# A change to a kernel

A Trainium2 kernel in Tile. Each change is traced through the code before it is run; then its result is given, and at the end why.

## The inputs

From the reference program:

~~~python
D_MODEL = 1024
BATCH = 1
SEQ = 1024
DEPTH = 2
CHUNK = 64
EPS = 1e-6
GMLP_BLOCK = 128
A_HEADS = 4
A_WIDTH = D_MODEL // 2
A_HEAD_DIM = A_WIDTH // A_HEADS
POOL_WINDOWS = (2, 4, 8, 16)
B_GROUPS = len(POOL_WINDOWS)
B_WIDTH = D_MODEL // 2
B_GROUP_DIM = B_WIDTH // B_GROUPS
AB_IN_WIDTH = 2 * A_WIDTH + B_WIDTH
AB_OUT_WIDTH = A_WIDTH + B_WIDTH
RWKV_HEAD_DIM = 64
RWKV_HEADS = D_MODEL // RWKV_HEAD_DIM
DECAY_RANK = max(32, round(1.8 * D_MODEL ** 0.5 / 32) * 32)
AAA_RANK = max(32, round(1.8 * D_MODEL ** 0.5 / 32) * 32)
MV_RANK = max(32, round(1.3 * D_MODEL ** 0.5 / 32) * 32)
GATE_RANK = max(32, round(0.6 * D_MODEL ** 0.8 / 32) * 32)
GN_EPS = 64e-5
FFN_HIDDEN = ((8 * D_MODEL // 3 + 255) // 256) * 256
N_EVEN = (DEPTH + 1) // 2
N_ODD = DEPTH // 2
kernel_name = "hybrid_gmlp_pool_rwkv7_stream_encoder"
~~~

The reference program's inputs, by name, type and shape:

~~~text
x: float32 [1, 1024, 1024]
mix_norm: float32 [2, 1024]
ffn_norm: float32 [2, 1024]
final_norm: float32 [1024]
ab_w_in: float32 [1, 1024, 1536]
ab_w_out: float32 [1, 1024, 1024]
sgu_gain: float32 [1, 512]
sgu_w_s: float32 [1, 4, 128, 128]
sgu_bias: float32 [1, 4, 128]
pool_w: float32 [1, 4, 128, 128]
pool_scale: float32 [1, 512]
rwkv_mu: float32 [1, 6, 1024]
rwkv_w_r: float32 [1, 1024, 1024]
rwkv_w_k: float32 [1, 1024, 1024]
rwkv_w_v: float32 [1, 1024, 1024]
rwkv_w_o: float32 [1, 1024, 1024]
rwkv_w0: float32 [1, 1024]
rwkv_w1: float32 [1, 1024, 64]
rwkv_w2: float32 [1, 64, 1024]
rwkv_a0: float32 [1, 1024]
rwkv_a1: float32 [1, 1024, 64]
rwkv_a2: float32 [1, 64, 1024]
rwkv_g1: float32 [1, 1024, 160]
rwkv_g2: float32 [1, 160, 1024]
rwkv_k_k: float32 [1, 1024]
rwkv_k_a: float32 [1, 1024]
rwkv_r_k: float32 [1, 16, 64]
rwkv_ln_w: float32 [1, 1024]
rwkv_ln_b: float32 [1, 1024]
rwkv_v0: float32 [0, 1024]
rwkv_v1: float32 [0, 1024, 32]
rwkv_v2: float32 [0, 32, 1024]
ffn_w_gate: float32 [2, 1024, 2816]
ffn_w_up: float32 [2, 1024, 2816]
ffn_w_down: float32 [2, 2816, 1024]
~~~

## The kernel

This version passes the check below. Parts that the changes do not touch are left out, as marked.

~~~python
import math
from contextlib import ExitStack
import concourse.bass as bass
import concourse.tile as tile
from concourse import mybir
from concourse.masks import make_identity
from concourse._compat import with_exitstack
F32 = mybir.dt.float32
F32R = mybir.dt.float32r
AF = mybir.ActivationFunctionType
ALU = mybir.AluOpType
PSUM = bass.MemoryType.PSUM
DRAM = bass.MemoryType.DRAM
P = 128
D = 1024
T = 1024
KT = D // P
HT = 512
NF = 2816 // P
EPS = 1e-6
GN_EPS = 64e-5
DEC = math.exp(-0.5)
WINS = (2, 4, 8, 16)
STOP = None
RATIO = 1.2
N0B = 1
N1A = 6
# ... lines 28 to 35 left out
):
    nc = tc.nc
    act, dve, pool, pe, sp = nc.scalar, nc.vector, nc.gpsimd, nc.tensor, nc.sync
    x = x.flatten_outer_dims()
    out = out.flatten_outer_dims()
    def open_pool(**kw):
        es = ExitStack()
        return es.enter_context(tc.tile_pool(reuse_waits="tile", **kw)), es
    def bc(ap, shape):
        return ap.to_broadcast(shape)
    const = ctx.enter_context(tc.tile_pool(name="const", bufs=1, side="left"))
    wst = ctx.enter_context(tc.tile_pool(name="wst", bufs=3, side="left"))
    dram = ctx.enter_context(tc.tile_pool(name="dram", bufs=1, space=DRAM))
    ident = const.tile([P, P], F32, name="ident")
    make_identity(nc, ident)
    ones = const.tile([P, P], F32, name="ones")
    pool.memset(ones, 1.0)
    onesd = const.tile([P, 1], F32, name="onesd")
    pool.memset(onesd, 1.0 / D)
    mhalf = const.tile([P, 16], F32, name="mhalf")
    pool.memset(mhalf, -0.5)
    C_MIX, C_FFN, C_MU, C_W0, C_A0, C_KK, C_KA, C_RK, C_LNB = 0, 16, 32, 80, 88, 96, 104, 112, 120
    vec = const.tile([P, P], F32, name="vec")
    vec2 = const.tile([P, 8], F32, name="vec2")
    omv = const.tile([P, P], F32, name="omv")
    hfv = const.tile([P, 16], F32, name="hfv")
    def col(c):
        return vec[:, c : c + 1]
    plan, raws, ready, pos = [], {}, {}, [0]
    acts, dests = set(), {}
    def push(key, parts, view=lambda t: t, dest=None):
        plan.append((key, parts, view, dest))
    def load_at(i):
        if i >= len(plan) or i in raws or (plan[i][0][0] in acts and plan[i][0][0] not in dests):
            return
        raw = wst.tile([P, D], F32, tag="raw", name="raw")
        for dst, src in plan[i][1]:
            act.dma_start(dst(raw), src)
        raws[i] = raw
    def whl():
        return wst.tile([P, D], F32R, tag="whi", name="whi"), wst.tile([P, D], F32R, tag="wlo", name="wlo")
    def split_at(i):
# ... lines 78 to 82 left out
        key, _, view, dest = plan[i]
        raw = raws[i]
# ... lines 85 to 87 left out
        hi, lo = (dest or whl)()
        split(view(raw), view(hi), view(lo))
        ready[i] = hi, lo
    def take(key):
        i = pos[0]
        assert plan[i][0] == key, (plan[i][0], key)
        pos[0] += 1
        split_at(i)
        load_at(i + 1)
        if i + 1 in raws:
            load_at(i + 2)
        if plan[i][3] != "raw":
            split_at(i + 1)
        return ready.pop(i)
    def split(src, hi, lo, eng=None):
        act.activation(hi, src, AF.Copy)
        (eng or dve).tensor_tensor(out=lo, in0=src, in1=hi.bitcast(F32), op=ALU.subtract)
    def colblk(w, m, n=P):
        return [(
            lambda raw: raw.rearrange("p (k m) -> p k m", m=P)[:, :, :n],
            w[:, m : m + n].rearrange("(k p) m -> p k m", p=P),
        )]
    def rowblk(w, r0, n=P):
        return [(lambda raw: raw[:n], w[r0 : r0 + n, :])]
    def kpair(w, kp, c0):
        return [(
            lambda raw: raw.rearrange("p (k m) -> p k m", k=2),
            w[kp * 256 : (kp + 1) * 256, c0 : c0 + 512].rearrange("(k p) m -> p k m", p=P),
        )]
    def v3(t):
        return t.rearrange("p (k m) -> p k m", m=P)
    w_in, w_out_ = ab_w_in[0], ab_w_out[0]
    ORD_Z = [11, 10, 9, 8]
    for h in range(2):
        for kp in range(4):
# ... lines 123 to 128 left out
    GROUPS = [list(range(a, min(a + 3, 18))) for a in range(0, 18, 3)] + [[18, 19], [20, 21]]
    def ffn_events(groups):
        for gi, g in enumerate(groups):
            for f in g:
                if gi == 0 or f != g[0]:
                    yield "g", f
                yield "u", f
            if gi + 1 < len(groups):
                yield "g", groups[gi + 1][0]
            yield "d", g
    def push_ffn(l, h, groups=GROUPS):
        for kind, f in ffn_events(groups):
            if kind == "g":
                push(("g", l, h, f), colblk(ffn_w_gate[l], f * P))
            elif kind == "u":
                push(("u", l, h, f), colblk(ffn_w_up[l], f * P))
            else:
                for ff in f:
                    push(("d", l, h, ff), rowblk(ffn_w_down[l], ff * P), dest=lambda: dests["d"]())
    def push_proj(h):
        push(("wa1", h), [
            (lambda raw: v3(raw)[:, :, 0:64], rwkv_w1[0].rearrange("(k p) m -> p k m", p=P)),
            (lambda raw: v3(raw)[:, :, 64:128], rwkv_a1[0].rearrange("(k p) m -> p k m", p=P)),
        ], dest="raw")
        push(("wa2", h), [(lambda raw: raw[0:64], rwkv_w2[0]), (lambda raw: raw[64:128], rwkv_a2[0])],
             dest=lambda: dests["wa2"]())
        push(("g1", h), colblk(rwkv_g1[0], 0))
        push(("g1b", h), colblk(rwkv_g1[0], 128, 32), lambda t: v3(t)[:, :, :32])
        push(("g2", h), rowblk(rwkv_g2[0], 0))
        push(("g2b", h), rowblk(rwkv_g2[0], 128, 32), lambda t: t[:32])
        for m in range(8):
            push(("k", h, m), colblk(rwkv_w_k[0], m * P))
            push(("r", h, m), colblk(rwkv_w_r[0], m * P))
        for cb in range(2):
            for kp in range(4):
                push(("v", h, cb, kp), kpair(rwkv_w_v[0], kp, cb * 512))
    def push_act(key, src):
        acts.add(key)
        for i in range(4):
            push((key, i), [(lambda raw: raw.rearrange("p (k t) -> p k t", k=2), src[:, 2 * i : 2 * i + 2, :])],
                 dest=lambda i=i: dests[key](i))
    def push_o(h):
        push_act(("y", h), y_d[h])
        for m in range(8):
            push(("o", h, m), colblk(rwkv_w_o[0], m * P))
    G0B = GROUPS[:N0B], GROUPS[N0B:]
    G1A = GROUPS[:N1A], GROUPS[N1A:]
    y_d = [dram.tile([P, KT, HT], F32, name=f"y_d{h}") for h in range(2)]
    n0_d = dram.tile([P, KT, HT], F32, name="n0_d")
    n1_d = dram.tile([P, KT, HT], F32, name="n1_d")
    push_ffn(0, 0)
    push_ffn(0, 1, G0B[0])
    push_proj(0)
    push_act("n0", n0_d)
    push_ffn(0, 1, G0B[1])
    push_o(0)
    push_proj(1)
    push_act("n1", n1_d)
    push_ffn(1, 0, G1A[0])
    push_o(1)
    push_ffn(1, 0, G1A[1])
    push_ffn(1, 1)
    nt = ctx.enter_context(tc.tile_pool(name="nt", bufs=1, side="left"))
    ha_pool, ha_es = open_pool(name="ha", bufs=1, side="left")
    hb_pool, hb_es = open_pool(name="hb", bufs=1, side="left")
    hB = hb_pool.tile([P, KT, HT], F32, name="hB")
    hA = ha_pool.tile([P, KT, HT], F32, name="hA")
    H = [hA, hB]
    h_d = {(h, i): dram.tile([P, KT, HT], F32, name=f"h_d{h}{i}") for h in range(2) for i in range(2)}
    psum = {}
    def open_psum(name, tags):
        es = ExitStack()
        pl = es.enter_context(tc.tile_pool(name=name, bufs=1, space=PSUM, reuse_waits="tile"))
        psum["pool"], psum["tags"] = pl, tags
        return es
    def pst(tag):
        t, n = psum["tags"][tag]
        return psum["pool"].tile([P, HT], F32, tag=t, bufs=n, name=t)
    def mmt():
        return pst("mm")
    def auxt():
        return pst("aux")
    DENSE = {"mm": ("mm", 5), "aux": ("aux", 3)}
    MIXED = {"mm": ("mm", 3), "aux": ("sm", 3), "sm": ("sm", 3)}
    PROJ = {"mm": ("mm", 3), "aux": ("aux", 4), "bo": ("bo", 1)}
    ps_es = open_psum("psd0", DENSE)
    def hsl(h):
        return slice(h * HT, (h + 1) * HT)
    def mm3(o, whi, wlo, xhi, xlo, first, last):
        pe.matmul(o, whi, xhi, start=first, stop=False)
        pe.matmul(o, whi, xlo, start=False, stop=False)
        pe.matmul(o, wlo, xhi, start=False, stop=last)
    def rsqrt(t):
        pool.tensor_tensor(out=t, in0=t, in1=mhalf[:, : t.shape[1]], op=ALU.pow)
    def norm_scale(h):
        acc = nt.tile([P, HT], F32, tag="nacc", bufs=1, name="nacc")
        act.activation(acc, H[h][:, 0, :], AF.Square)
        for k in range(1, KT):
            sq = nt.tile([P, HT], F32, tag="nsq", bufs=2, name="nsq")
# ... lines 228 to 232 left out
        rs = nt.tile([P, 4], F32, tag="nrs", bufs=1, name="nrs")
        dve.tensor_scalar(out=rs, in0=st[:, 0:4], scalar1=EPS, scalar2=None, op0=ALU.add)
        rsqrt(rs)
        dg = nt.tile([P, 4, P], F32, tag="nsq", bufs=2, name="ndg")
# ... lines 237 to 242 left out
    def act_tiles(pool_):
        return [pool_.tile([P, KT, HT], F32R, tag=t, name=t) for t in ("ahi", "alo")]
    def norm_split(h, c0, pool_=None, spill=None):
        b = norm_scale(h)
        if pool_ is not None:
            hi, lo = act_tiles(pool_)
        for k in range(KT):
            hn = nt.tile([P, HT], F32, tag="nsq", bufs=2, name="hn")
            dve.scalar_tensor_tensor(
                out=hn, in0=H[h][:, k, :], scalar=col(c0 + k), in1=b, op0=ALU.mult, op1=ALU.mult
            )
            if pool_ is not None:
                split(hn, hi[:, k, :], lo[:, k, :])
            if spill is not None:
                sp.dma_start(spill[:, k, :], hn)
        return (hi, lo) if pool_ is not None else None
    def stream_act(key, pool_):
        tiles = act_tiles(pool_)
        dests[key] = lambda i: [t[:, 2 * i : 2 * i + 2, :].rearrange("p k t -> p (k t)") for t in tiles]
        for i in range(4):
            take((key, i))
        return tiles
    def dense(o, whi, wlo, xhi, xlo):
        wh, wl = v3(whi), v3(wlo)
        for k in range(KT):
            mm3(o, wh[:, k, :], wl[:, k, :], xhi[:, k, :], xlo[:, k, :], k == 0, k == KT - 1)
    def residual(m, h, o):
        dve.tensor_tensor(out=H[h][:, m, :], in0=H[h][:, m, :], in1=o, op=ALU.add)
    for tt in range(8):
        xt = wst.tile([P, D], F32, tag="raw", name="xt")
# ... lines 273 to 284 left out
        if tt == 0:
            vrow = wst.tile([P, D], F32, tag="raw", name="vrow")
            vl = vrow[:, :P]
            def ld(c, src, n):
                act.dma_start(vl[c : c + n], src)
            ld(C_MIX, mix_norm.rearrange("l (k p) -> (l k) p", p=P), 16)
# ... lines 291 to 310 left out
    actp, actp_es = open_pool(name="act0", bufs=2, side="right")
    l0, l0_es = open_pool(name="l0", bufs=1, side="right")
    wsT = l0.tile([P, 4, P], F32, name="wsT")
    pw = l0.tile([P, 4, P], F32, name="pw")
    bsb = l0.tile([P, 4, P], F32, name="bsb")
    ws = wst.tile([P, D], F32, tag="raw", name="ws")
# ... lines 317 to 324 left out
    tcnt = l0.tile([P, 16], F32, name="tcnt")
# ... lines 326 to 328 left out
    hn = [norm_split(h, C_MIX, actp) for h in range(2)]
    vt = [l0.tile([P, HT], F32, tag="vz", bufs=8, name="vt") for _ in range(8)]
    vss = l0.tile([P, 8], F32, name="vss")
    for h in range(2):
        ops = [mmt() for _ in range(4)]
        for kp in range(4):
# ... lines 335 to 344 left out
        for j in range(4):
            act.activation(vt[h * 4 + j], ops[j], AF.Gelu)
            sq = nt.tile([P, HT], F32, tag="nsq", bufs=2, name="vsq")
# ... lines 348 to 354 left out
    mx = l0.tile([P, 4, T], F32, name="mx")
# ... lines 356 to 369 left out
    for m in ORD_Z:
# ... lines 371 to 373 left out
        prev = None
        for h in range(2):
            zq = l0.tile([P, HT], F32, tag="vz", bufs=8, name="zq")
# ... lines 377 to 379 left out
            zp = l0.tile([P, 16 + HT], F32, tag="zp", bufs=3, name="zp")
# ... lines 381 to 387 left out
            while w < win:
                n = l0.tile([P, 16 + HT], F32, tag="zw", bufs=2, name="zw")
# ... lines 390 to 404 left out
    for m in range(4):
        whi, wlo = take(("in", m))
        for h in range(2):
            o = mmt()
            dense(o, whi, wlo, *hn[h])
            u = l0.tile([P, HT], F32, tag="u", bufs=2, name="u")
            act.activation(u, o, AF.Gelu)
            dve.tensor_tensor(out=mx[:, m, hsl(h)], in0=mx[:, m, hsl(h)], in1=u, op=ALU.mult)
    ys = []
    for h in range(2):
        hi = actp.tile([P, KT, HT], F32R, tag="ahi", name="yhi")
        lo = actp.tile([P, KT, HT], F32R, tag="alo", name="ylo")
# ... lines 417 to 421 left out
    KORD = (4, 5, 6, 7, 0, 1, 2, 3)
    def out_block(w, xs, h, m, kord):
        wh, wl = v3(w[0]), v3(w[1])
        o = mmt()
        for i, k in enumerate(kord):
            mm3(o, wh[:, k, :], wl[:, k, :], xs[0][:, k, :], xs[1][:, k, :], i == 0, i == KT - 1)
        residual(m, h, o)
# ... lines 429 to 433 left out
    def dump(h):
        for j in range(4):
            tt = h * 4 + j
            for q in range(2):
                o = auxt()
                for jj in range(4):
                    pe.transpose(o[:, jj * P : (jj + 1) * P], H[h][:, q * 4 + jj, j * P : (j + 1) * P], ident)
                ot = wst.tile([P, D], F32, tag="raw", name="ot")
                dve.tensor_copy(ot[:, :512], o)
                sp.dma_start(out[tt * P : (tt + 1) * P, q * 512 : (q + 1) * 512], ot[:, :512])
    def fin_all():
        for e in pools[::-1]:
            e.close()
# ... lines 447 to 451 left out
    def ffn(l, h, hn, fp, groups=GROUPS):
        dests["d"] = lambda: (fp.tile([P, D], F32R, tag="wdhi", bufs=3, name="wdhi"),
                              fp.tile([P, D], F32R, tag="wdlo", bufs=3, name="wdlo"))
        sg, hid = {}, {}
        for kind, f in ffn_events(groups):
            if kind == "g":
                wg = take(("g", l, h, f))
                o = mmt()
                dense(o, *wg, *hn)
                sg[f] = fp.tile([P, HT], F32, tag="sg", bufs=2, name="sg")
                act.activation(sg[f], o, AF.Silu)
                yield
            elif kind == "u":
                wu = take(("u", l, h, f))
                o = mmt()
                dense(o, *wu, *hn)
                s = sg.pop(f)
                dve.tensor_tensor(out=s, in0=s, in1=o, op=ALU.mult)
                hi = fp.tile([P, HT], F32R, tag="hidhi", bufs=3, name="hidhi")
                lo = fp.tile([P, HT], F32R, tag="hidlo", bufs=3, name="hidlo")
                act.activation(hi, s, AF.Copy)
                dve.tensor_tensor(out=lo, in0=s, in1=hi.bitcast(F32), op=ALU.subtract)
                hid[f] = (hi, lo)
                yield
            else:
                wd = {}
                for ff in f:
                    wd[ff] = take(("d", l, h, ff))
                for m in range(KT):
                    o = mmt()
                    ms = slice(m * P, (m + 1) * P)
                    for i, ff in enumerate(f):
                        mm3(o, wd[ff][0][:, ms], wd[ff][1][:, ms], *hid[ff], i == 0, i == len(f) - 1)
                    residual(m, h, o)
                    yield
    def drive(dense_gen, side_gen=None, ratio=1.0):
        due = 0.0
        for _ in dense_gen:
            due += ratio
            while side_gen is not None and due >= 1.0:
                due -= 1.0
                if next(side_gen, "end") == "end":
                    side_gen = None
        if side_gen is not None:
            for _ in side_gen:
                pass
    NCH = T // 64
    ar_d = [dram.tile([8, P, 8, 2, 64], F32, name=f"ar_d{h}") for h in range(2)]
    bk_d = [dram.tile([8, P, 8, 2, 64], F32, name=f"bk_d{h}") for h in range(2)]
    v_d = [dram.tile([HT, D], F32, name=f"v_d{h}") for h in range(2)]
    g_d = [dram.tile([P, KT, HT], F32, name=f"g_d{h}") for h in range(2)]
    x1_d = [dram.tile([8, 2, 32, 8, 32], F32, name=f"x1_d{h}") for h in range(2)]
    xt_d = [dram.tile([8, 2, 2, 32, 8, 32], F32, name=f"xt_d{h}") for h in range(2)]
    at_d = [dram.tile([8, P, HT], F32, name=f"at_d{h}") for h in range(2)]
    pct = const.tile([P, NCH, 8], F32, name="pct")
    bon = const.tile([P, 8, 16], F32, name="bon")
    hlast = const.tile([P, KT, 1], F32, name="hlast")
    def c64(t):
        return t.rearrange("p (c t) -> p c t", t=64)
    def dense2(o, whi, wlo, xs, n=P):
        wh, wl = v3(whi), v3(wlo)
        for k in range(KT):
            mm3(o, wh[:, k, :n], wl[:, k, :n], xs[k][0], xs[k][1], k == 0, k == KT - 1)
    def sigm(dst, th):
        pool.tensor_scalar(out=dst, in0=th, scalar1=0.5, scalar2=0.5, op0=ALU.mult, op1=ALU.add)
    def project(h, last_h_pool):
        ep, ep_es = open_pool(name=f"ep{h}", bufs=1, side="right")
        np_, np_es = open_pool(name=f"np{h}", bufs=1, side="right")
        def tmp(tag, bufs=1, shape=None, dt=F32):
            return ep.tile(shape or [P, HT], dt, tag=tag, bufs=bufs, name=tag)
        hn1 = np_.tile([P, KT, 1 + HT], F32, name="hn1")
# ... lines 523 to 531 left out
        if h == 0:
            pool.tensor_copy(hlast, hn1[:, :, HT : HT + 1])
        if h == 0:
            sp.dma_start(h_d[0, 0], H[0])
        else:
            sp.dma_start(h_d[1, 1], H[1])
        last_h_pool.close()
        rp, rp_es = open_pool(name=f"rp{h}", bufs=1, side="right")
        def xpair():
            return (rp.tile([P, HT + 2], F32R, tag="xhi", bufs=16, name="xhi"),
                    rp.tile([P, HT + 2], F32R, tag="xlo", bufs=16, name="xlo"))
        w2 = tmp("w2hi", 1, [P, D], F32R), tmp("w2lo", 1, [P, D], F32R)
        w2hi, w2lo = w2
        dests["wa2"] = lambda: w2
        raw = take(("wa1", h))
# ... lines 547 to 558 left out
        for k in range(KT):
            xh, xl = xpair()
            split(hn1[:, k, :], xh[:, : 1 + HT], xl[:, : 1 + HT], pool if k % 2 else dve)
            for (wh, wl), c0 in ((wcur, 1), (wprv, 0)):
                sl = slice(c0, c0 + HT)
# ... lines 564 to 570 left out
        def mix(i):
            res = []
            for k in range(KT):
                c = C_MU + 8 * i + k
                t = tmp("mixt", 2)
                act.activation(t, hn1[:, k, 1:], AF.Identity, scale=omv[:, c : c + 1])
                dve.scalar_tensor_tensor(
                    out=t, in0=hn1[:, k, 0:HT], scalar=col(c), in1=t, op0=ALU.mult, op1=ALU.add
                )
                hi, lo = xpair()
                split(t, hi[:, :HT], lo[:, :HT], pool if k % 2 else dve)
                res.append((hi[:, :HT], lo[:, :HT]))
            return res
# ... lines 584 to 591 left out
        xs = mix(5)
# ... lines 593 to 605 left out
        for m in range(KT):
# ... lines 607 to 611 left out
            act.activation(t, o, AF.Copy)
            sp.dma_start(g_d[h][:, m, :], t)
        xk = mix(2)
        xr = mix(0)
        bo = pst("bo")
        iats, prev = {}, None
        def interact(p, ar, bk):
            oa = auxt()
            for c in range(8):
                for r in range(2):
                    pe.matmul(
                        oa[rows[r], c * 64 : (c + 1) * 64], bk[rows[r], c, 0, :], ar[rows[r], c, 0, :],
                        start=True, stop=True,
                    )
            at = tmp("kkn", 2)
            act.activation(at, oa, AF.Copy)
            if p % 4 == 0:
                iats[0] = tmp("iat", 1, [P, 32, 32])
            sp.dma_start(at_d[h][p], at)
            for r in range(2):
                for q in range(2):
                    b0 = ((p % 4 * 2 + r) * 2 + q) * 8
                    sp.dma_start(
                        iats[0][b0 : b0 + 8],
                        c64(at_d[h][p])[r * 64 + q * 32 : r * 64 + q * 32 + 32, :, q * 32 : q * 32 + 32].rearrange(
                            "s c t -> c s t"
                        ),
                    )
        def bonus(p, kt):
            for j in range(4):
                pe.matmul(
                    bo[:, j * 16 + 2 * p : j * 16 + 2 * p + 2], kt[:, j * P : (j + 1) * P], ind2, start=True, stop=True
                )
        def late(p, ar, bk, kt):
            interact(p, ar, bk)
            bonus(p, kt)
            if p % 4 == 3:
                invert(h, p - 3, iats[0], tmp)
        for p in range(KT):
            ms = slice(p * P, (p + 1) * P)
            wk = take(("k", h, p))
            o = mmt()
            dense2(o, *wk, xk)
            kt = tmp("k", 2)
            sq = tmp("kkn", 2)
            act.activation(sq, o, AF.Square, scale=col(C_KK + p))
            act.activation(kt, o, AF.Copy)
# ... lines 659 to 682 left out
            o = mmt()
            dense2(o, *wr, xr)
            rb = auxt()
            for j in range(4):
# ... lines 687 to 715 left out
        xs = mix(3)
        for cb in range(2):
            os_ = [(mmt, auxt)[(j + 2 * cb) // 2 % 2]() for j in range(4)]
            for kp in range(4):
                whi, wlo = take(("v", h, cb, kp))
                whi, wlo = (w.rearrange("p (k m) -> p k m", k=2) for w in (whi, wlo))
                for kk in range(2):
                    k = 2 * kp + kk
                    for j in range(4):
                        sl = slice(j * P, (j + 1) * P)
                        pe.matmul(os_[j], xs[k][0][:, sl], whi[:, kk], start=(k == 0), stop=False)
                        pe.matmul(os_[j], xs[k][0][:, sl], wlo[:, kk], start=False, stop=False)
                        pe.matmul(os_[j], xs[k][1][:, sl], whi[:, kk], start=False, stop=(k == KT - 1))
            for j in range(4):
                t = tmp("mixt", 2)
                act.activation(t, os_[j], AF.Copy)
                sp.dma_start(v_d[h][j * P : (j + 1) * P, cb * 512 : (cb + 1) * 512], t)
        rp_es.close()
        np_es.close()
        ep_es.close()
    def invert(h, p0, iat, tmp):
        xi = tmp("xi", 1, [P, 32, 32])
        xf = xi.rearrange("p i c -> p (i c)")
        pool.memset(xf, 0.0)
        pool.memset(xf[:, 0:1024:33], 1.0)
        for j in range(31):
            n = 31 - j
            t = tmp("it", 1, [P, 256])[:, : n * (j + 1)].rearrange("p (i c) -> p i c", c=j + 1)
            sh = [P, n, j + 1]
            dve.tensor_tensor(
                out=t, in0=bc(iat[:, j, j + 1 : 32].unsqueeze(2), sh), in1=bc(xi[:, j, 0 : j + 1].unsqueeze(1), sh),
                op=ALU.mult,
            )
            xs = xi[:, j + 1 : 32, 0 : j + 1]
            dve.tensor_tensor(out=xs, in0=xs, in1=t, op=ALU.add)
        xti = tmp("xti", 1, [P, 32, 32])
        dve.tensor_copy(xti, xi.rearrange("p i c -> p c i"))
        for pj in range(4):
            for r in range(2):
                for q in range(2):
                    b0 = ((pj * 2 + r) * 2 + q) * 8
                    if q == 0:
                        sp.dma_start(x1_d[h][:, r, :, p0 + pj, :], xi[b0 : b0 + 8])
                    sp.dma_start(xt_d[h][:, r, q, :, p0 + pj, :], xti[b0 : b0 + 8])
    rows = [slice(0, 64), slice(64, 128)]
    W = {}
    def b8(t):
        return bc(t.unsqueeze(1), [P, 8, 64])
    gm = const.tile([P, P], F32, name="gm")
# ... lines 765 to 771 left out
    state_d = const.tile([P, 8, 64], F32, name="state_d")
    pool.memset(state_d, 0.0)
    yps = {}
    def recur(h, wp):
        def wt(tag, bufs, shape):
            return wp.tile(shape, F32, tag=tag, bufs=bufs, name=tag)
        def smt():
            return pst("sm").rearrange("p (a b) -> p a b", b=64)
# ... lines 780 to 782 left out
        S = [state_d]
        def prod(lhs, rhs):
            o = smt()
            for p in range(8):
                for r in range(2):
                    pe.matmul(o[rows[r], p, :], lhs(r, p), rhs(r, p), start=True, stop=True)
            return o
        def prep(c):
# ... lines 791 to 798 left out
            XT = wt("XT", 2, [P, 8, 64])
            x1 = wt("x1", 2, [P, 8, 32])
            for r in range(2):
                for q in range(2):
                    b0 = r * 64 + q * 32
                    sp.dma_start(XT[b0 : b0 + 32, :, q * 32 : q * 32 + 32], xt_d[h][c, r, q])
                sp.dma_start(x1[r * 64 : r * 64 + 32], x1_d[h][c, r])
                pool.memset(XT[r * 64 + 32 : r * 64 + 64, :, 0:32], 0.0)
            yield
            gt = wt("gt", 2, [P, 8, 2, P])
# ... lines 809 to 861 left out
        def chain(c):
# ... lines 863 to 865 left out
            Q = wt("Q", 1, [P, 8, 64])
# ... lines 867 to 886 left out
            if c % 2 == 0:
                ypair[0] = psum["pool"].tile([P, 2, 8, 64], F32, tag="y", bufs=1, name="yp")
# ... lines 889 to 897 left out
        def post(jj):
            yp = ypair[0]
            j = h * 4 + jj
            gch = wt("gch", 1, [P, 8, P])
            sp.dma_start(gch, g_d[h][:, :, jj * P : (jj + 1) * P])
            vch = wt("vch", 1, [P, 8, 2, 64])
            sp.dma_start(vch, v_d[h][jj * P : (jj + 1) * P, :].rearrange("t (p r d) -> t p r d", r=2, d=64))
            st = wt("st", 1, [P, 2, 8, 6])
            for r in range(2):
                for p in range(8):
                    dve.bn_stats(out=st[:, r, p, :], in_=yp[:, r, p, :])
            sts = st.rearrange("p a b s -> p (a b) s")
            mean, dm, var = (wt(n, 1, [P, 16]) for n in ("mean", "dm", "var"))
            me, mo, ve, vo = (sts[:, :, i] for i in (1, 4, 2, 5))
            dve.tensor_tensor(out=mean, in0=me, in1=mo, op=ALU.add)
            dve.tensor_tensor(out=dm, in0=me, in1=mo, op=ALU.subtract)
            dve.tensor_tensor(out=var, in0=ve, in1=vo, op=ALU.add)
            dve.scalar_tensor_tensor(out=dm, in0=dm, scalar=16.0, in1=dm, op0=ALU.mult, op1=ALU.mult)
            dve.tensor_tensor(out=var, in0=var, in1=dm, op=ALU.add)
            dve.tensor_scalar(out=var, in0=var, scalar1=1.0 / 64, scalar2=GN_EPS, op0=ALU.mult, op1=ALU.add)
            rsqrt(var)
            dve.scalar_tensor_tensor(out=mean, in0=mean, scalar=-0.5, in1=var, op0=ALU.mult, op1=ALU.mult)
            yield
            ysb = wt("ysb", 1, [P, 8, 2, 64])
            for r in range(2):
                for p in range(8):
                    i = r * 8 + p
                    act.activation(
                        ysb[:, p, r, :], yp[:, r, p, :], AF.Identity, scale=var[:, i : i + 1], bias=mean[:, i : i + 1]
                    )
            yield
            yf, vf = (t.rearrange("t p r d -> t (p r d)") for t in (ysb, vch))
            pool.tensor_tensor(out=yf, in0=yf, in1=lnw, op=ALU.mult)
            v16 = vch.rearrange("t p r d -> t (p r) d")
            pool.tensor_tensor(out=v16, in0=v16, in1=bc(bon[:, j, :].unsqueeze(2), [P, 16, 64]), op=ALU.mult)
            pool.tensor_tensor(out=yf, in0=yf, in1=vf, op=ALU.add)
            yield
            for q in range(2):
                o = pst("sm").rearrange("p (a b) -> p a b", b=P)
                for i in range(4):
                    pe.transpose(o[:, i, :], yf[:, (q * 4 + i) * P : (q * 4 + i + 1) * P], ident)
                for i in range(4):
                    m = q * 4 + i
                    dve.scalar_tensor_tensor(
                        out=gch[:, m, :], in0=o[:, i, :], scalar=col(C_LNB + m), in1=gch[:, m, :],
                        op0=ALU.add, op1=ALU.mult,
                    )
                yield
            sp.dma_start(y_d[h][:, :, jj * P : (jj + 1) * P], gch)
        yield from prep(0)
        for c in range(8):
# ... lines 949 to 951 left out
            if c % 2 == 1:
                yield from post(c // 2)
    def out_proj(h, actp):
        ys = stream_act(("y", h), actp)
        yield
        for m in range(KT):
            out_block(take(("o", h, m)), ys, h, m, range(KT))
            yield
    def final(h):
        for j in range(4):
            tt = h * 4 + j
            os_ = []
            ss = nt.tile([P, 2], F32, tag="fss", bufs=2, name="fss")
            for q in range(2):
                o = auxt()
                os_.append(o)
                for jj in range(4):
                    pe.transpose(o[:, jj * P : (jj + 1) * P], H[h][:, q * 4 + jj, j * P : (j + 1) * P], ident)
                sq = nt.tile([P, HT], F32, tag="nsq", bufs=2, name="fsq")
                act.activation(sq, o, AF.Square, accum_out=ss[:, q : q + 1])
            dve.tensor_tensor(out=ss[:, 0:1], in0=ss[:, 0:1], in1=ss[:, 1:2], op=ALU.add)
            dve.tensor_scalar(
                out=ss[:, 0:1], in0=ss[:, 0:1], scalar1=1.0 / D, scalar2=EPS, op0=ALU.mult, op1=ALU.add
            )
            rsqrt(ss[:, 0:1])
            ot = wst.tile([P, D], F32, tag="raw", name="ot")
            for q in range(2):
                cs = slice(q * 512, (q + 1) * 512)
                dve.scalar_tensor_tensor(
                    out=ot[:, cs], in0=os_[q], scalar=ss[:, 0:1], in1=fgb[:, cs], op0=ALU.mult, op1=ALU.mult
                )
            sp.dma_start(out[tt * P : (tt + 1) * P, :], ot)
    def reload(pool_, h, src):
        H[h] = pool_.tile([P, KT, HT], F32, tag="h", name="h")
        sp.dma_start(H[h], src)
    a, a_es = open_pool(name="act0a", bufs=1, side="right")
    f, f_es = open_pool(name="ffn0", bufs=1, side="right")
    b, b_es = open_pool(name="act0b", bufs=1, side="left")
    hnA = norm_split(0, C_FFN, a)
    drive(ffn(0, 0, hnA, f))
    hnB = norm_split(1, C_FFN, b, n0_d)
    drive(ffn(0, 1, hnB, f, G0B[0]))
    sp.dma_start(h_d[1, 0], H[1])
    for e in (b_es, hb_es, f_es, a_es, ps_es):
        e.close()
    ps_es = open_psum("psp0", PROJ)
    project(0, ha_es)
    ps_es.close()
    ps_es = open_psum("psm0", MIXED)
    hb_pool, hb_es = open_pool(name="hb1", bufs=1, side="left")
    wp, wp_es = open_pool(name="wp0", bufs=1, side="left")
    a, a_es = open_pool(name="act1", bufs=1, side="right")
    f, f_es = open_pool(name="ffn1", bufs=1, side="right")
    hnB = stream_act("n0", a)
    reload(hb_pool, 1, h_d[1, 0])
    drive(ffn(0, 1, hnB, f, G0B[1]), recur(0, wp), RATIO)
    f_es.close()
    wp_es.close()
    ps_es.close()
    ps_es = open_psum("psd1", DENSE)
    ha_pool, ha_es = open_pool(name="ha1", bufs=1, side="right")
    reload(ha_pool, 0, h_d[0, 0])
    drive(out_proj(0, a))
    norm_split(0, C_FFN + 8, spill=n1_d)
    sp.dma_start(h_d[0, 1], H[0])
    if STOP == "mix1":
        dump(0)
    ha_es.close()
    a_es.close()
    ps_es.close()
    ps_es = open_psum("psp1", PROJ)
    project(1, hb_es)
    ps_es.close()
    ps_es = open_psum("psm1", MIXED)
    wp, wp_es = open_pool(name="wp1", bufs=1, side="left")
    a, a_es = open_pool(name="act2", bufs=1, side="right")
    f, f_es = open_pool(name="ffn2", bufs=1, side="right")
    hp, hp_es = open_pool(name="ha2", bufs=1, side="right")
    hnA = stream_act("n1", a)
    reload(hp, 0, h_d[0, 1])
    drive(ffn(1, 0, hnA, f, G1A[0]), recur(1, wp), RATIO)
    wp_es.close()
    ps_es.close()
    ps_es = open_psum("psd2", DENSE)
    b, b_es = open_pool(name="act3", bufs=1, side="left")
    hb_pool, hb_es = open_pool(name="hb2", bufs=1, side="left")
    fgb_pool, fgb_es = open_pool(name="fgb", bufs=1, side="left")
    fgb = fgb_pool.tile([P, D], F32, name="fgb")
    act.dma_start(fgb, final_norm.partition_broadcast(P))
    reload(hb_pool, 1, h_d[1, 1])
    drive(out_proj(1, b))
    if STOP == "mix1":
        dump(1)
    hnB = norm_split(1, C_FFN + 8, b)
    end = {"mix1": lambda h: None, "ffn1": dump}.get(STOP, final)
    drive(ffn(1, 0, hnA, f, G1A[1]))
# ... lines 1048 to 1050 left out
    for e in (fgb_es, hb_es, b_es, hp_es, f_es, a_es, ps_es):
        e.close()
_INS = [
# ... lines 1054 to 1058 left out
_OUTS = [((1, 1024, 1024), "float32")]
def kernel(**inputs):
# ... lines 1061 to 1067 left out
    for name in _INS:
        a = _np.ascontiguousarray(inputs[name])
        arrays[f"in_{name}_dram"] = a
        args.append(nc.dram_tensor(f"in_{name}_dram", a.shape, _mybir.dt.from_np(a.dtype), kind="ExternalInput").ap())
    for i, (shape, dtype) in enumerate(_OUTS):
        dt = _mybir.dt.from_np(_np.dtype(dtype))
        args.append(nc.dram_tensor(f"out_{i}_dram", shape, dt, kind="ExternalOutput").ap())
# ... lines 1075 to 1079 left out
~~~

## The check

Each version is built for the chip and then run in the instruction-level simulator with its race detector on. The run must end, and the outputs must be finite and agree with the reference within bounds. A version can fail by a data race, a semaphore race, a deadlock, NaN or inf, wrong values, a read of memory that it has not written, or a refusal by the build. The simulator fills memory that was never written with NaN and refuses most reads of bytes that still belong to an earlier tile. Tile gives a tile its slot at its first write; tiles of one tag take their slots in the order in which the code first writes them, while other ready work may be reordered; a deadlock over slots is found when the kernel is built.

## Change 1, to the kernel above

~~~diff
--- before.py
+++ after.py
@@ -22,9 +22,8 @@
 DEC = math.exp(-0.5)
 WINS = (2, 4, 8, 16)
 STOP = None
-RATIO = 1.2
-N0B = 1
-N1A = 6
+RATIO = 1.8
+INV = 5
 @with_exitstack
 def tile_trunk(
     ctx: ExitStack,
@@ -145,7 +144,7 @@
             else:
                 for ff in f:
                     push(("d", l, h, ff), rowblk(ffn_w_down[l], ff * P), dest=lambda: dests["d"]())
-    def push_proj(h):
+    def push_proj(h, nxt):
         push(("wa1", h), [
             (lambda raw: v3(raw)[:, :, 0:64], rwkv_w1[0].rearrange("(k p) m -> p k m", p=P)),
             (lambda raw: v3(raw)[:, :, 64:128], rwkv_a1[0].rearrange("(k p) m -> p k m", p=P)),
@@ -159,34 +158,37 @@
         for m in range(8):
             push(("k", h, m), colblk(rwkv_w_k[0], m * P))
             push(("r", h, m), colblk(rwkv_w_r[0], m * P))
+        pieces = push_act(*nxt)
         for cb in range(2):
             for kp in range(4):
                 push(("v", h, cb, kp), kpair(rwkv_w_v[0], kp, cb * 512))
+                next(pieces, None)
     def push_act(key, src):
         acts.add(key)
         for i in range(4):
-            push((key, i), [(lambda raw: raw.rearrange("p (k t) -> p k t", k=2), src[:, 2 * i : 2 * i + 2, :])],
+            yield push((key, i), [(lambda raw: raw.rearrange("p (k t) -> p k t", k=2), src[:, 2 * i : 2 * i + 2, :])],
                  dest=lambda i=i: dests[key](i))
     def push_o(h):
-        push_act(("y", h), y_d[h])
         for m in range(8):
             push(("o", h, m), colblk(rwkv_w_o[0], m * P))
-    G0B = GROUPS[:N0B], GROUPS[N0B:]
-    G1A = GROUPS[:N1A], GROUPS[N1A:]
+    G0B = [[0]], [[1, 2, 3], [4, 5, 6], [7, 8, 9], [10, 11, 12], [13, 14, 15], [16, 17, 18]], [[19], [20, 21]]
+    G1A = GROUPS[:6], GROUPS[6:7], GROUPS[7:]
     y_d = [dram.tile([P, KT, HT], F32, name=f"y_d{h}") for h in range(2)]
     n0_d = dram.tile([P, KT, HT], F32, name="n0_d")
     n1_d = dram.tile([P, KT, HT], F32, name="n1_d")
     push_ffn(0, 0)
     push_ffn(0, 1, G0B[0])
-    push_proj(0)
-    push_act("n0", n0_d)
+    push_proj(0, ("n0", n0_d))
     push_ffn(0, 1, G0B[1])
+    list(push_act(("y", 0), y_d[0]))
+    push_ffn(0, 1, G0B[2])
     push_o(0)
-    push_proj(1)
-    push_act("n1", n1_d)
+    push_proj(1, ("n1", n1_d))
     push_ffn(1, 0, G1A[0])
+    list(push_act(("y", 1), y_d[1]))
+    push_ffn(1, 0, G1A[1])
     push_o(1)
-    push_ffn(1, 0, G1A[1])
+    push_ffn(1, 0, G1A[2])
     push_ffn(1, 1)
     nt = ctx.enter_context(tc.tile_pool(name="nt", bufs=1, side="left"))
     ha_pool, ha_es = open_pool(name="ha", bufs=1, side="left")
@@ -256,9 +258,12 @@
             if spill is not None:
                 sp.dma_start(spill[:, k, :], hn)
         return (hi, lo) if pool_ is not None else None
-    def stream_act(key, pool_):
+    def open_act(key, pool_):
         tiles = act_tiles(pool_)
         dests[key] = lambda i: [t[:, 2 * i : 2 * i + 2, :].rearrange("p k t -> p (k t)") for t in tiles]
+        return tiles
+    def stream_act(key, pool_):
+        tiles = open_act(key, pool_)
         for i in range(4):
             take((key, i))
         return tiles
@@ -460,7 +465,7 @@
                 dense(o, *wg, *hn)
                 sg[f] = fp.tile([P, HT], F32, tag="sg", bufs=2, name="sg")
                 act.activation(sg[f], o, AF.Silu)
-                yield
+                yield 1.0
             elif kind == "u":
                 wu = take(("u", l, h, f))
                 o = mmt()
@@ -472,7 +477,7 @@
                 act.activation(hi, s, AF.Copy)
                 dve.tensor_tensor(out=lo, in0=s, in1=hi.bitcast(F32), op=ALU.subtract)
                 hid[f] = (hi, lo)
-                yield
+                yield 1.0
             else:
                 wd = {}
                 for ff in f:
@@ -483,11 +488,11 @@
                     for i, ff in enumerate(f):
                         mm3(o, wd[ff][0][:, ms], wd[ff][1][:, ms], *hid[ff], i == 0, i == len(f) - 1)
                     residual(m, h, o)
-                    yield
+                    yield len(f) / 8
     def drive(dense_gen, side_gen=None, ratio=1.0):
         due = 0.0
-        for _ in dense_gen:
-            due += ratio
+        for weight in dense_gen:
+            due += ratio * weight
             while side_gen is not None and due >= 1.0:
                 due -= 1.0
                 if next(side_gen, "end") == "end":
@@ -500,8 +505,8 @@
     bk_d = [dram.tile([8, P, 8, 2, 64], F32, name=f"bk_d{h}") for h in range(2)]
     v_d = [dram.tile([HT, D], F32, name=f"v_d{h}") for h in range(2)]
     g_d = [dram.tile([P, KT, HT], F32, name=f"g_d{h}") for h in range(2)]
-    x1_d = [dram.tile([8, 2, 32, 8, 32], F32, name=f"x1_d{h}") for h in range(2)]
-    xt_d = [dram.tile([8, 2, 2, 32, 8, 32], F32, name=f"xt_d{h}") for h in range(2)]
+    x1_d = [dram.tile([8, 2, 8, 32, 32], F32, name=f"x1_d{h}") for h in range(2)]
+    xt_d = [dram.tile([2, 8, 2, 8, 32, 32], F32, name=f"xt_d{h}") for h in range(2)]
     at_d = [dram.tile([8, P, HT], F32, name=f"at_d{h}") for h in range(2)]
     pct = const.tile([P, NCH, 8], F32, name="pct")
     bon = const.tile([P, 8, 16], F32, name="bon")
@@ -514,11 +519,7 @@
             mm3(o, wh[:, k, :n], wl[:, k, :n], xs[k][0], xs[k][1], k == 0, k == KT - 1)
     def sigm(dst, th):
         pool.tensor_scalar(out=dst, in0=th, scalar1=0.5, scalar2=0.5, op0=ALU.mult, op1=ALU.add)
-    def project(h, last_h_pool):
-        ep, ep_es = open_pool(name=f"ep{h}", bufs=1, side="right")
-        np_, np_es = open_pool(name=f"np{h}", bufs=1, side="right")
-        def tmp(tag, bufs=1, shape=None, dt=F32):
-            return ep.tile(shape or [P, HT], dt, tag=tag, bufs=bufs, name=tag)
+    def project_norm(h, np_):
         hn1 = np_.tile([P, KT, 1 + HT], F32, name="hn1")
         if h == 0:
             pool.memset(hn1[:, :, 0:1], 0.0)
@@ -531,15 +532,16 @@
             )
         if h == 0:
             pool.tensor_copy(hlast, hn1[:, :, HT : HT + 1])
-        if h == 0:
-            sp.dma_start(h_d[0, 0], H[0])
-        else:
-            sp.dma_start(h_d[1, 1], H[1])
-        last_h_pool.close()
-        rp, rp_es = open_pool(name=f"rp{h}", bufs=1, side="right")
-        def xpair():
-            return (rp.tile([P, HT + 2], F32R, tag="xhi", bufs=16, name="xhi"),
-                    rp.tile([P, HT + 2], F32R, tag="xlo", bufs=16, name="xlo"))
+        return hn1
+    def project(h, hn1, before_v):
+        ep, ep_es = open_pool(name=f"ep{h}", bufs=1, side="right")
+        rpA, rpA_es = open_pool(name=f"rpA{h}", bufs=1, side="right")
+        rpB, rpB_es = open_pool(name=f"rpB{h}", bufs=1, side="left")
+        rps = [rpA, rpB]
+        def tmp(tag, bufs=1, shape=None, dt=F32):
+            return ep.tile(shape or [P, HT], dt, tag=tag, bufs=bufs, name=tag)
+        def xpair(i):
+            return [rps[i].tile([P, HT + 2], F32R, tag=f"{s}{i}", bufs=8, name=s) for s in ("xhi", "xlo")]
         w2 = tmp("w2hi", 1, [P, D], F32R), tmp("w2lo", 1, [P, D], F32R)
         w2hi, w2lo = w2
         dests["wa2"] = lambda: w2
@@ -557,7 +559,7 @@
         o = mmt()
         n = 0
         for k in range(KT):
-            xh, xl = xpair()
+            xh, xl = xpair(0)
             split(hn1[:, k, :], xh[:, : 1 + HT], xl[:, : 1 + HT], pool if k % 2 else dve)
             for (wh, wl), c0 in ((wcur, 1), (wprv, 0)):
                 sl = slice(c0, c0 + HT)
@@ -568,7 +570,7 @@
         act.activation(t[0:64], o[0:64], AF.Tanh)
         act.activation(t[64:128], o[64:128], AF.Copy)
         split(t, twhi, twlo)
-        def mix(i):
+        def mix(i, ring):
             res = []
             for k in range(KT):
                 c = C_MU + 8 * i + k
@@ -577,7 +579,7 @@
                 dve.scalar_tensor_tensor(
                     out=t, in0=hn1[:, k, 0:HT], scalar=col(c), in1=t, op0=ALU.mult, op1=ALU.add
                 )
-                hi, lo = xpair()
+                hi, lo = xpair(ring)
                 split(t, hi[:, :HT], lo[:, :HT], pool if k % 2 else dve)
                 res.append((hi[:, :HT], lo[:, :HT]))
             return res
@@ -589,7 +591,7 @@
         pool.memset(ind2, 0.0)
         pool.memset(ind2[0:64, 0:1], 1.0)
         pool.memset(ind2[64:128, 1:2], 1.0)
-        xs = mix(5)
+        xs = mix(5, 1)
         sgs = []
         for nm, n, tags in (("g1", P, ("sg", "av")), ("g1b", 32, ("cum", "em"))):
             wg = take((nm, h))
@@ -611,10 +613,10 @@
             t = tmp("epx", 2)
             act.activation(t, o, AF.Copy)
             sp.dma_start(g_d[h][:, m, :], t)
-        xk = mix(2)
-        xr = mix(0)
+        xk = mix(2, 0)
+        xr = mix(0, 1)
         bo = pst("bo")
-        iats, prev = {}, None
+        prev = None
         def interact(p, ar, bk):
             oa = auxt()
             for c in range(8):
@@ -625,33 +627,41 @@
                     )
             at = tmp("kkn", 2)
             act.activation(at, oa, AF.Copy)
-            if p % 4 == 0:
-                iats[0] = tmp("iat", 1, [P, 32, 32])
-            sp.dma_start(at_d[h][p], at)
-            for r in range(2):
+            if p % 4 == 3:
+                iat = tmp("iat", 1, [P, 32, 32])
                 for q in range(2):
-                    b0 = ((p % 4 * 2 + r) * 2 + q) * 8
-                    sp.dma_start(
-                        iats[0][b0 : b0 + 8],
-                        c64(at_d[h][p])[r * 64 + q * 32 : r * 64 + q * 32 + 32, :, q * 32 : q * 32 + 32].rearrange(
-                            "s c t -> c s t"
-                        ),
-                    )
+                    for j in range(4):
+                        b0 = q * 64 + j * 16
+                        for r in range(2):
+                            sp.dma_start(
+                                iat[b0 + r * 8 : b0 + r * 8 + 8],
+                                c64(at_d[h][p - 3 + j])[
+                                    r * 64 + q * 32 : r * 64 + q * 32 + 32, :, q * 32 : q * 32 + 32
+                                ].rearrange("s c t -> c s t"),
+                            )
+                return iat
         def bonus(p, kt):
             for j in range(4):
                 pe.matmul(
                     bo[:, j * 16 + 2 * p : j * 16 + 2 * p + 2], kt[:, j * P : (j + 1) * P], ind2, start=True, stop=True
                 )
+        inv = []
         def late(p, ar, bk, kt):
-            interact(p, ar, bk)
+            iat = interact(p, ar, bk)
             bonus(p, kt)
-            if p % 4 == 3:
-                invert(h, p - 3, iats[0], tmp)
+            if iat is not None:
+                inv.append(invert(h, p - 3, iat, tmp))
+        def invert_on(n):
+            while inv and n:
+                n -= 1
+                if next(inv[0], "end") == "end":
+                    inv.pop(0)
         for p in range(KT):
             ms = slice(p * P, (p + 1) * P)
             wk = take(("k", h, p))
             o = mmt()
             dense2(o, *wk, xk)
+            invert_on(INV)
             kt = tmp("k", 2)
             sq = tmp("kkn", 2)
             act.activation(sq, o, AF.Square, scale=col(C_KK + p))
@@ -682,6 +692,7 @@
             wr = take(("r", h, p))
             o = mmt()
             dense2(o, *wr, xr)
+            invert_on(INV)
             rb = auxt()
             for j in range(4):
                 for r in range(2):
@@ -713,11 +724,15 @@
             prev = (p, ar, bk, kt)
         late(*prev)
         dve.tensor_copy(bon[:, h * 4 : h * 4 + 4, :], bo[:, 0:64].rearrange("p (a b) -> p a b", b=16))
-        xs = mix(3)
+        rpB_es.close()
+        xs = mix(3, 0)
+        before_v()
         for cb in range(2):
             os_ = [(mmt, auxt)[(j + 2 * cb) // 2 % 2]() for j in range(4)]
             for kp in range(4):
                 whi, wlo = take(("v", h, cb, kp))
+                if cb == 0:
+                    take((f"n{h}", kp))
                 whi, wlo = (w.rearrange("p (k m) -> p k m", k=2) for w in (whi, wlo))
                 for kk in range(2):
                     k = 2 * kp + kk
@@ -726,12 +741,13 @@
                         pe.matmul(os_[j], xs[k][0][:, sl], whi[:, kk], start=(k == 0), stop=False)
                         pe.matmul(os_[j], xs[k][0][:, sl], wlo[:, kk], start=False, stop=False)
                         pe.matmul(os_[j], xs[k][1][:, sl], whi[:, kk], start=False, stop=(k == KT - 1))
+                invert_on(INV)
             for j in range(4):
                 t = tmp("mixt", 2)
                 act.activation(t, os_[j], AF.Copy)
                 sp.dma_start(v_d[h][j * P : (j + 1) * P, cb * 512 : (cb + 1) * 512], t)
-        rp_es.close()
-        np_es.close()
+        invert_on(99)
+        rpA_es.close()
         ep_es.close()
     def invert(h, p0, iat, tmp):
         xi = tmp("xi", 1, [P, 32, 32])
@@ -748,15 +764,15 @@
             )
             xs = xi[:, j + 1 : 32, 0 : j + 1]
             dve.tensor_tensor(out=xs, in0=xs, in1=t, op=ALU.add)
+            yield
+        sp.dma_start(x1_d[h][p0 : p0 + 4].rearrange("p r c i j -> (p r c) (i j)"), xf[0:64])
         xti = tmp("xti", 1, [P, 32, 32])
         dve.tensor_copy(xti, xi.rearrange("p i c -> p c i"))
-        for pj in range(4):
-            for r in range(2):
-                for q in range(2):
-                    b0 = ((pj * 2 + r) * 2 + q) * 8
-                    if q == 0:
-                        sp.dma_start(x1_d[h][:, r, :, p0 + pj, :], xi[b0 : b0 + 8])
-                    sp.dma_start(xt_d[h][:, r, q, :, p0 + pj, :], xti[b0 : b0 + 8])
+        for q in range(2):
+            sp.dma_start(
+                xt_d[h][q, p0 : p0 + 4].rearrange("p r c i j -> (p r c) (i j)"),
+                xti[q * 64 : q * 64 + 64].rearrange("p c i -> p (c i)"),
+            )
     rows = [slice(0, 64), slice(64, 128)]
     W = {}
     def b8(t):
@@ -801,8 +817,10 @@
             for r in range(2):
                 for q in range(2):
                     b0 = r * 64 + q * 32
-                    sp.dma_start(XT[b0 : b0 + 32, :, q * 32 : q * 32 + 32], xt_d[h][c, r, q])
-                sp.dma_start(x1[r * 64 : r * 64 + 32], x1_d[h][c, r])
+                    sp.dma_start(
+                        XT[b0 : b0 + 32, :, q * 32 : q * 32 + 32], xt_d[h][q, :, r, c].rearrange("p i j -> i p j")
+                    )
+                sp.dma_start(x1[r * 64 : r * 64 + 32], x1_d[h][:, r, c].rearrange("p i j -> i p j"))
                 pool.memset(XT[r * 64 + 32 : r * 64 + 64, :, 0:32], 0.0)
             yield
             gt = wt("gt", 2, [P, 8, 2, P])
@@ -951,12 +969,9 @@
                 yield from prep(c + 1)
             if c % 2 == 1:
                 yield from post(c // 2)
-    def out_proj(h, actp):
-        ys = stream_act(("y", h), actp)
-        yield
+    def out_proj(h, ys):
         for m in range(KT):
             out_block(take(("o", h, m)), ys, h, m, range(KT))
-            yield
     def final(h):
         for j in range(4):
             tt = h * 4 + j
@@ -984,51 +999,64 @@
     def reload(pool_, h, src):
         H[h] = pool_.tile([P, KT, HT], F32, tag="h", name="h")
         sp.dma_start(H[h], src)
+    np_, np_es = open_pool(name="np0", bufs=1, side="right")
     a, a_es = open_pool(name="act0a", bufs=1, side="right")
     f, f_es = open_pool(name="ffn0", bufs=1, side="right")
     b, b_es = open_pool(name="act0b", bufs=1, side="left")
     hnA = norm_split(0, C_FFN, a)
     drive(ffn(0, 0, hnA, f))
     hnB = norm_split(1, C_FFN, b, n0_d)
+    hn1 = project_norm(0, np_)
+    sp.dma_start(h_d[0, 0], H[0])
     drive(ffn(0, 1, hnB, f, G0B[0]))
     sp.dma_start(h_d[1, 0], H[1])
-    for e in (b_es, hb_es, f_es, a_es, ps_es):
+    for e in (b_es, hb_es, ha_es, f_es, a_es, ps_es):
         e.close()
+    def early(key, name):
+        def go():
+            a, nxt["a_es"] = open_pool(name=name, bufs=1, side="left")
+            nxt["hn"] = open_act(key, a)
+        return go
+    nxt = {}
     ps_es = open_psum("psp0", PROJ)
-    project(0, ha_es)
+    project(0, hn1, early("n0", "act1"))
+    np_es.close()
     ps_es.close()
     ps_es = open_psum("psm0", MIXED)
     hb_pool, hb_es = open_pool(name="hb1", bufs=1, side="left")
     wp, wp_es = open_pool(name="wp0", bufs=1, side="left")
-    a, a_es = open_pool(name="act1", bufs=1, side="right")
     f, f_es = open_pool(name="ffn1", bufs=1, side="right")
-    hnB = stream_act("n0", a)
     reload(hb_pool, 1, h_d[1, 0])
-    drive(ffn(0, 1, hnB, f, G0B[1]), recur(0, wp), RATIO)
+    drive(ffn(0, 1, nxt["hn"], f, G0B[1]), recur(0, wp), RATIO)
+    wp_es.close()
+    y, y_es = open_pool(name="y0", bufs=1, side="left")
+    ys = stream_act(("y", 0), y)
+    drive(ffn(0, 1, nxt["hn"], f, G0B[2]))
     f_es.close()
-    wp_es.close()
     ps_es.close()
+    np_, np_es = open_pool(name="np1", bufs=1, side="right")
     ps_es = open_psum("psd1", DENSE)
     ha_pool, ha_es = open_pool(name="ha1", bufs=1, side="right")
     reload(ha_pool, 0, h_d[0, 0])
-    drive(out_proj(0, a))
+    hn1 = project_norm(1, np_)
+    sp.dma_start(h_d[1, 1], H[1])
+    out_proj(0, ys)
     norm_split(0, C_FFN + 8, spill=n1_d)
     sp.dma_start(h_d[0, 1], H[0])
     if STOP == "mix1":
         dump(0)
-    ha_es.close()
-    a_es.close()
-    ps_es.close()
+    for e in (ha_es, y_es, hb_es, nxt["a_es"], ps_es):
+        e.close()
     ps_es = open_psum("psp1", PROJ)
-    project(1, hb_es)
+    project(1, hn1, early("n1", "act2"))
+    np_es.close()
     ps_es.close()
     ps_es = open_psum("psm1", MIXED)
+    hp, hp_es = open_pool(name="ha2", bufs=1, side="left")
     wp, wp_es = open_pool(name="wp1", bufs=1, side="left")
-    a, a_es = open_pool(name="act2", bufs=1, side="right")
     f, f_es = open_pool(name="ffn2", bufs=1, side="right")
-    hp, hp_es = open_pool(name="ha2", bufs=1, side="right")
-    hnA = stream_act("n1", a)
     reload(hp, 0, h_d[0, 1])
+    hnA = nxt["hn"]
     drive(ffn(1, 0, hnA, f, G1A[0]), recur(1, wp), RATIO)
     wp_es.close()
     ps_es.close()
@@ -1039,16 +1067,18 @@
     fgb = fgb_pool.tile([P, D], F32, name="fgb")
     act.dma_start(fgb, final_norm.partition_broadcast(P))
     reload(hb_pool, 1, h_d[1, 1])
-    drive(out_proj(1, b))
+    ys = stream_act(("y", 1), b)
+    drive(ffn(1, 0, hnA, f, G1A[1]))
+    out_proj(1, ys)
     if STOP == "mix1":
         dump(1)
     hnB = norm_split(1, C_FFN + 8, b)
     end = {"mix1": lambda h: None, "ffn1": dump}.get(STOP, final)
-    drive(ffn(1, 0, hnA, f, G1A[1]))
+    drive(ffn(1, 0, hnA, f, G1A[2]))
     end(0)
     drive(ffn(1, 1, hnB, f))
     end(1)
-    for e in (fgb_es, hb_es, b_es, hp_es, f_es, a_es, ps_es):
+    for e in (fgb_es, hb_es, b_es, hp_es, nxt["a_es"], f_es, ps_es):
         e.close()
 _INS = [
     "x", "mix_norm", "ffn_norm", "final_norm", "ab_w_in", "ab_w_out", "sgu_gain", "sgu_w_s", "sgu_bias",
~~~

### Trace

1. The hunks, in the diff's order.
 - Constants: `RATIO` 1.8, `INV = 5`, `N0B`/`N1A` gone.
 - `push_proj(h, nxt)`: interleaves four activation pieces with the `v` pushes.
 - `push_act` becomes a generator, and `push_o` loses its `y` pushes.
 - `G0B`/`G1A` get three parts each, and the push order changes.
 - `open_act` is split out of `stream_act`.
 - `ffn` yields weights, and `drive` multiplies by them.
 - `x1_d` becomes [8,2,8,32,32] and `xt_d` becomes [2,8,2,8,32,32].
 - `project_norm` is split off. The ring pool becomes `rpA` (right) and `rpB` (left), 8 slots per tag.
 - `interact`: `iat` is made only at p % 4 == 3, with partitions ordered q, pair, r, chunk.
 - `invert` is a generator stepped by `invert_on`.
 - `prep` reads the new DRAM layouts.
 - `out_proj` is a plain function. The main sequence opens and closes pools in another order.

2. Does the plan order match the takes? For cb=0 the pushes are v0, (n0,0), v1, (n0,1), v2, (n0,2), v3, (n0,3). In cb=1 the first `next(pieces, None)` ends the generator and the others return None. The takes are `take(("v", h, cb, kp))` and then, for cb == 0, `take((f"n{h}", kp))`: the same list. `before_v()` sets `dests["n0"]` before the first `v` take, so `load_at` then admits the piece. After it, `push_ffn(0,1,G0B[1])`, the y pieces, `G0B[2]` and `push_o(0)` match `drive(... G0B[1])`, `stream_act(("y", 0), y)`, `drive(... G0B[2])` and `out_proj(0, ys)`. Layer 1 matches likewise.

3. Are all 22 hidden blocks covered? G0B gives 0, 1..18, 19, and 20 with 21. G1A gives 0..17, 18 with 19, and 20 with 21. No group has more than three members, so the three `hidhi` and `wdhi` slots suffice.

4. Pool order per side at the first transition. Left holds ha, hb, act0b and the closes are `b_es, hb_es, ha_es`. Right holds np0, act0a, ffn0 and the closes are f, a. In `project`, right holds np0, ep0, rpA0, closed as rpA, ep, then `np_es`. On the left, rpB0 closes before act1 opens. Later, left holds act1, hb1, y0, closed as `y_es, hb_es, nxt["a_es"]`. At the end left holds act2, ha2, act3, hb2, fgb, closed in reverse. Stack order is kept.

5. Space. The old ring was 32 tiles of 514*4 = 2056 bytes, or 65,792; each new half is 32,896. act1 takes 2 * 16,384 = 32,768 after rpB has closed, so it fits in the freed half. The FFN phase gains np0's 8*513*4 = 16,416 bytes. Its printed pools are wst 36,864, ha and hb 32,768, the two activation pools 65,536, f 40,960, np0 16,416 and nt about 6.3 KB: near 199 KB, with const about 6 KB plus unprinted tiles. The usable size on trn2 is about 208 KiB, 212,992 bytes, by the Trainium skill's "SBUF — State Buffer" page. The total cannot be completed, and the printed part fits.

6. Ring reuse. Ring 0 holds the `hn1` splits, then xk, then `mix(3, 0)`; ring 1 holds `mix(5, 1)`, then xr. xr's last reader is `dense2(o, *wr, xr)` at p=7, before `rpB_es.close()`. xk is last read at p=7 as well. Eight tiles per use meet eight slots.

7. H and the spills. `project_norm(0, np_)` runs after `ffn(0, 0)` has completed H[0], and `sp.dma_start(h_d[0, 0], H[0])` precedes `ha_es`' close. For h=1 it follows `G0B[2]`, so H[1] is complete. `hlast` is written with h=0 first.

8. The inversion layout. `b0 = q * 64 + j * 16` plus `r * 8` and chunk c gives the partition q*64 + j*16 + r*8 + c. The stores flatten (p r c) with 4*2*8 = 64 rows: `xf[0:64]` is q=0 for `x1_d`, and `xti[q*64 : q*64+64]` goes to `xt_d[h][q, ...]`. `prep` reads `xt_d[h][q, :, r, c]`, shape [8,32,32], turned to i p j = [32,8,32], which fits its destination. The layout is consistent.

9. Stepping. `invert` needs 31 yields and a 32nd call to store. Can the second `iat` (one slot) be requested first? The place of `late` inside the p loop is left out: either 30 or 35 calls precede the final `late(*prev)`. With 30, the j=30 step is traced after the second `iat`'s DMA, but it needs nothing from that tile, so it can run and release the slot. The v phase then offers 8 * 5 = 40 calls against 2 + 32, and `invert_on(99)` finishes.

10. Who writes `at_d` before the new read? The old body was `act.activation(at, oa, AF.Copy)`, then `sp.dma_start(at_d[h][p], at)`, then the gather from `c64(at_d[h][p])`. In the diff that store carries a minus sign:
 `-            sp.dma_start(at_d[h][p], at)`
 and no plus line restores it. The new body is the copy to `at`, then `if p % 4 == 3:` with `iat = tmp(...)` and the DMAs.

11. Run by hand. At p=0, 1, 2: eight chunks of matmuls fill `oa`, the copy fills `at`, and the function returns None; `at` has no reader. At p=3: for q=0, j=0, r=0 the DMA reads `c64(at_d[h][0])[0:32, :, 0:32]` into `iat[0:8]`. Nothing has written `at_d[0][0]`. The same holds for j=1..3 and again at p=7 with `at_d[h][4..7]`.

12. Could a left-out line write it? `at` is local to `interact`, whose body is fully printed, and `late` discards nothing that holds this product. `at_d` is otherwise named only where it is allocated. So the source of all these gathers is a DRAM tile with no writer.

13. What follows from it: `iat` would carry the fill of never-written memory, NaN, into `xi`, `x1_d`, `xt_d` and the recurrence. The unwritten read itself is met before any NaN in an output, and occurs on every schedule.

14. Weighing: plan order, pools, rings and inversion layout hold on the printed lines. The removed store to `at_d` is certain, and its first consequence should be the DMA into `iat` at p=3 of `project(0)`, reading memory that was never written. NaN in the output is the later symptom of the same fault.

Verdict before the run: it reads memory that it has not written, or goes out of bounds (chance of passing: 3 in 100).

### Result

The version produced NaN or inf.

~~~text
NonfiniteError: at_d0_1897 has 8192 nan elements, 100%
~~~

## Trying a fix

Steps 10 to 12 found it: `at_d0_1897` is the unwritten `at_d[0]`, and 8192 is one gather's 8 by 32 by 32 elements, all NaN. The repair restores the removed store for every p, outside the `p % 4 == 3` branch, where `at` is still held.

~~~diff
--- before.py
+++ after.py
@@ -628,4 +628,5 @@
             at = tmp("kkn", 2)
             act.activation(at, oa, AF.Copy)
+            sp.dma_start(at_d[h][p], at)
             if p % 4 == 3:
                 iat = tmp("iat", 1, [P, 32, 32])
~~~

Each of the eight pairs again fills `at_d[h][p]` before the gathers at p = 3 and p = 7 read four of them, and Tile makes those reads wait for the stores. No tile is added, so space is unchanged; `at` holds its `kkn` slot until its store ends, as in the kernel before the change. The remaining risk is a fault in the new inversion layout that the NaN hid; the printed shapes agree, so a pass is likely. Chance of passing: 90 in 100.

The patched version passed the check.

The run confirms that the missing store was the fault: with that one line back the check passes, and it finds no second fault behind it. The patch cures the fault, adds only the order that the gathers need, and gives up no part of the change: the batched gathers, the new inversion layout and the stepped inversion all stay. The patched version was not run on a chip. The printed code shows no other place to mend.

## Why change 1 failed

The rule comes from the check's own text: memory never written is filled with NaN, so a read needs a writer ordered before it. The old kernel had the same kind of gather, protected by the store just before it. On a chip (not run) the gathers would fetch whatever HBM held, and `invert` would build `xi` and `xti` from it, so the outputs would be wrong there too.

The trace in hindsight. The report came as non-finite data found at the read, whereas step 14 worded it as "reading memory that was never written", so the reported kind differs from the one forecast, with the same fault behind both. Step 10 decided the case by finding the minus line with no plus line restoring it; step 12 excluded another writer.

The patched version settles step 9's doubt over the single `iat` slot, where the place of `late` was left out, and step 5's incomplete space sum: both parts stand unchanged in it and it passes. The layout of step 8 stands in it too.

To carry over. When a change moves or batches the reads of a scratch tile, check that every index that the batch reads still has a store ordered before the read, whether that store stays in each iteration or moves with the reads.
